# A change to a kernel

A Trainium2 kernel in raw Bass. Each change is traced through the code before it is run; then its result is given, and at the end why.

## The inputs

From the reference program:

~~~python
D_MODEL = 1024
BATCH = 1
SEQ = 512
DEPTH = 1
CHUNK = 64
Q_BLOCK = 128
SB_WIDTH = D_MODEL // 2
SB_HEAD_DIM = 64
SB_HEADS = SB_WIDTH // SB_HEAD_DIM
ML_WIDTH = D_MODEL - SB_WIDTH
ML_HEADS = 4
ML_HEAD_DIM = ML_WIDTH // ML_HEADS
MIX_WIDTH = SB_WIDTH + ML_WIDTH
CONV_WIDTH = 4
IN_SIZES = (SB_WIDTH, SB_WIDTH, SB_WIDTH, 2 * ML_WIDTH, ML_WIDTH, ML_WIDTH, ML_HEADS, ML_HEADS)
IN_WIDTH = 3 * SB_WIDTH + 4 * ML_WIDTH + 2 * ML_HEADS
PEER_HEADS = 8
PEER_NKEYS = 128
PEER_EXPERTS = PEER_NKEYS * PEER_NKEYS
PEER_TOPK = 16
PEER_QDIM = 256
PEER_HALF = PEER_QDIM // 2
PEER_TOKEN_BLOCK = 128
N_MOD = 6
EPS = 1e-6
DEPTH_2 = 2
N_META = 16
EPS_2 = 1e-5
N_A_LAYERS = DEPTH_2 // 2
N_B_LAYERS = DEPTH_2 - N_A_LAYERS
DIFF_HEAD_DIM = 64
DIFF_HEADS = D_MODEL // (2 * DIFF_HEAD_DIM)
DIFF_V_DIM = 2 * DIFF_HEAD_DIM
ROPE_THETA = 500000.0
ROT_DIM = DIFF_HEAD_DIM // 4
MLA_HEADS = D_MODEL // 64
MLA_NOPE = 64
MLA_ROPE = 32
MLA_V = 64
Q_LORA = 3 * D_MODEL // 8
CONV_W = 3
def setup_inputs(seed=0):
    out = dict(first_inputs(seed))
    for name, value in second_inputs(seed + 1).items():
        if name != "x":
            out[name + "_2"] = value
    return out
def setup_inputs(seed=0):
    import zlib
    import numpy as np
    out = dict(_drawn_inputs(seed))
    spreads = {}
    factors = {'g_norm1': 3.521,
     'b_igate': 64.0,
     'g_q_sb': 5.896,
     'g_k_sb': 5.667,
     'g_out_sb': 3.327,
     'g_out_ml': 4.29,
     'a_lambda_q1_2': 8.0,
     'a_sub_norm_2': 3.963,
     'kv_norm_2': 8.0,
     'kv_a_norm_2': 8.0,
     'b_attn_norm_2': 8.0,
     'b_q_a_norm_2': 8.0,
     'ffn_norm_2': 3.373,
     'ffn_conv_b_2': 8.0,
     'final_norm_2': 8.071}
    for name, (base, spread) in spreads.items():
        noise = np.random.default_rng([zlib.crc32(name.encode()), seed]).standard_normal(out[name].shape)
        drawn = base * np.exp(spread * noise) if base else spread * noise
        out[name] = __import__('jax').numpy.asarray(drawn.astype(out[name].dtype))
    for name, factor in factors.items():
        out[name] = (out[name] * factor).astype(out[name].dtype)
    return out
~~~

## The kernel

This version passes the check below. Parts that the changes do not touch are left out, as marked.

~~~python
from contextlib import ExitStack
import math
import numpy as np
import concourse.bass as bass
from concourse import mybir
F32 = mybir.dt.float32
F32R = mybir.dt.float32r
U32 = mybir.dt.uint32
BF16 = mybir.dt.bfloat16
ALU = mybir.AluOpType
ACT = mybir.ActivationFunctionType
AX = mybir.AxisListType.X
P = 128
D = 1024
DC = D // P
SEQ = 512
META = 16
L = META + SEQ
HALF = L // 2
TB = SEQ // P
BANK = 512
SB_HEADS, SB_DIM = 8, 64
ML_HEADS, ML_DIM = 4, 128
CONV1 = 4
PEER_HEADS, NKEYS, TOPK = 8, 128, 16
QH = 2 * PEER_HEADS
NSEL = PEER_HEADS * TOPK
DIFF_HEADS, DIFF_DIM, DIFF_V = 8, 64, 128
MLA_HEADS, NOPE, ROPE, MLA_V = 16, 64, 32, 64
QK_MLA = NOPE + ROPE
Q_LORA, KV_LORA = 384, 256
QC, KVC = Q_LORA // P, KV_LORA // P
QK_TILES = 2 * DC
KR_ROPE = 3 * QK_TILES + 3
HEAD_PAIRS = MLA_HEADS // 2
PER_ROPE = P // ROPE
ROPE_TILES = MLA_HEADS // PER_ROPE
ROPE_STEPS = 2 + PER_ROPE
DIFF_META_STEPS, DIFF_META_ACTS = 7, 3
DIFF_RECS = 3 * DIFF_HEADS * TB
D_UNITS = DIFF_HEADS * TB
D_PAIRS = 2 * D_UNITS
D_FF = 2816
FC = D_FF // P
CONV2 = 3
CHUNK = 64
EPS1, EPS2 = 1e-6, 1e-5
LAM_INIT = 0.8 - 0.6 * math.exp(-0.3 * 0)
BIG = 1e30
LOWEST = -3.0e38
SLOT = 1024
RING = 4
STAGES = [("qk_sb", 2), ("v_sb", 1), ("qk_ml", 2), ("v_ml", 1),
          ("o_ml", 1),
          ("w_out", 2), ("peer_q", 4), ("experts_u", 16), ("experts", 48), ("v_diff", 2), ("qk_diff", 4), ("o_diff", 2),
          ("ffn0", 12), ("mla", 4), ("o_mla", 2), ("ffn1", 12)]
TURN = {}
_t = 0
for _n, _k in STAGES:
    TURN[_n] = _t
    _t += _k
TURNS = _t
FFN_PARTS = (6, 6, 6, 4)
FFN_FIRST = (0, 6, 12, 18)
LIVE = 12
HALVES = 2 * RING
PASS_UNITS = 12
PRODUCTS = ("A11", "A22", "S1", "A12", "S2", "S4", "S3")
SUMS = ("S1", "S2", "S4", "S3")
KEPT = ("A11", "S1", "S2", "S3")
def ffn_units():
# ... lines 72 to 85 stand in the diff
    return units
FFN_UNITS = ffn_units()
NUNITS = len(FFN_UNITS)
UNIT = {u: m for m, u in enumerate(FFN_UNITS)}
OUT_SLOTS = DC * FC // 8
TAIL_SLOT = 3 * PASS_UNITS // 2
RING_SLOTS = 2 * FC + OUT_SLOTS - TAIL_SLOT
ADDS = len(FFN_PARTS) * DC
LATER = NUNITS - RING_SLOTS
VEC = {}
VECS = [("b_ada", 6 * DC), ("g_norm1", DC), ("conv_w", DC * CONV1), ("g_q_sb", 1), ("g_k_sb", 1),
        ("g_out_sb", 4), ("g_out_ml", 4), ("g_norm2", DC), ("b_igate", 1), ("b_fgate", 1),
        ("w_gates", DC * 36), ("a_attn_norm", DC), ("lambdas", 4), ("a_sub_norm", 1), ("kv_norm", DC),
        ("kv_a_norm", KVC), ("b_attn_norm", DC), ("b_q_a_norm", QC), ("ffn_norm", 2 * DC),
        ("ffn_conv_w", 2 * FC * CONV2), ("ffn_conv_b", 2 * FC), ("final_norm", DC), ("eps", 2)]
NVEC = 0
for _n, _k in VECS:
    VEC[_n] = NVEC
    NVEC += _k
CONST = {}
NCONST = 0
for _n, _k in [("ones", P), ("ident", P), ("ones64", P), ("sums", 2 * P), ("iota", P),
               ("late", P), ("hidden", P), ("pick_head", ML_HEADS * P), ("first_half", P), ("lowest", CHUNK)]:
    CONST[_n] = NCONST
    NCONST += _k
TABLE = {"cos": 0, "sin": L, "swap": 2 * L}
NTABLE = 2 * L + P
TILES = 64
GATHERED = P
ND = SEQ - GATHERED
DB = ND // P
STEP = 32
STEPS = ND // STEP
BATCH = 4
GROUP = 2 * BATCH
QUAD = 4 * STEP
GBUFS = 6
SCALED = 4
DOT_STEPS = NSEL // 8
LOG_SEQ = 9
PADS = 5
ROW_MINS = 2
ROW_STEPS = ROW_MINS + LOG_SEQ + 3
MAX_STEPS = LOG_SEQ + 2
class Norm:
    squares = 0
    groups = 0
    sums = 0
    uses = 0
    adds = 0
    def __init__(self, groups, tokens, bank=None, merged=None):
        self.chunks = groups
        self.T = tokens
        self.bank = bank
        self.merged = merged
        self.q0, self.g0 = Norm.squares, Norm.groups
        self.s0, self.u0, self.a0 = Norm.sums, Norm.uses, Norm.adds
        n = sum(len(g) for g in groups)
        Norm.squares += n
        Norm.groups += len(groups)
        Norm.sums += n if merged is None else 1
        Norm.uses += len(groups) if merged is None else 0
# ... lines 148 to 159 left out
def build(nc, c_d, ada_d, stream, ffn_out_d, consts_d, vecs_d, tables_d, x_d, keys_d, u_rows, v_rows, chunks_d, act_d, gates_d, out_d):
    with ExitStack() as ctx:
# ... lines 162 to 359 left out
        def part_of(f):
            return next(p for p in reversed(range(len(FFN_PARTS))) if f >= FFN_FIRST[p])
        def gated_at(f):
            p = part_of(f)
            return p % 2 * (LIVE // 2) + f - FFN_FIRST[p]
        def half_of(w, m):
            return w[:, m % HALVES // 2, m % 2 * BANK:(m % 2 + 1) * BANK]
        def out_block(o, i):
            p = o // PASS_UNITS
            n = 4 * (o - p * PASS_UNITS) + i
            return p, n // FFN_PARTS[p], n % FFN_PARTS[p]
        def out_unit(p, t):
            n = FFN_PARTS[p]
            return UNIT["out", p * PASS_UNITS + (t * n + n - 1) // 4]
# ... lines 374 to 379 left out
        def out_buffer(q):
            return q % 2 if q >= PASS_UNITS else 0
# ... lines 382 to 385 left out
        def raw_half(k, m):
            kind, i = FFN_UNITS[m]
            if kind in SUMS:
                return s_sum[k][SUMS.index(kind)]
            if kind == "out":
                q = i // 2
                src = out_raw[k][out_buffer(q)] if q < TAIL_SLOT else ring[:, (2 * FC + q - TAIL_SLOT) % RING, :]
                return src[:, i % 2 * BANK:(i % 2 + 1) * BANK]
            s = (2 * i + (kind == "A22")) % RING
            return ring[:, s, BANK:] if kind in ("A12", "A22") else ring[:, s, 0:BANK]
# ... lines 396 to 403 left out
        def sb_seen(g, s):
            qs = [q for q in SB_QUERIES[g] if q >= s]
            first = SB_SLOTS[g].index((s, qs[0]))
# ... lines 407 to 418 left out
        M_UNITS = [(2 * pr + e, b) for pr in range(HEAD_PAIRS) for b in range(TB) for e in range(2)]
# ... lines 420 to 599 left out
        def turns(eng, n, body):
# ... lines 601 to 603 left out
            elif n > 2:
# ... lines 605 to 608 left out
        def norm_sums(pe, n, lhsT, only=None):
            k = 0
            for g, group in enumerate(n.chunks):
                gi = n.g0 + g
                dst = ms_psum(n, gi)
                for j, _ in enumerate(group):
# ... lines 615 to 664 left out
        def norm_rstd(act, n, src, scale, eps, ready=None, behind=None):
            k = 0
            for g in range(len(n.chunks) + 1):
                if g < len(n.chunks):
                    for _ in n.chunks[g]:
                        norm_square(act, n, src, k, ready)
                        k += 1
                if g:
                    norm_root(act, n, g - 1, scale, eps)
                    if behind is not None:
                        behind(g - 1)
# ... lines 676 to 745 left out
        def span(eng, lo, hi, body):
# ... lines 747 to 751 left out
            elif hi > lo:
# ... lines 753 to 774 left out
            if pr % 2:
                eng.wait_ge(slot_used, used(MLA_TURN, Q_SLOT + pr // 2))
            else:
                eng.wait_ge(head_made, 16 + pr // 2 + 1)
        def query_pair(pr):
            return (3 + pr) % 4
        def value_rows(i):
            b = i % 5
            return (0, META) if b == 0 else (META + (b - 1) * P, META + b * P)
        def unit0(k):
            return TURN[f"ffn{k}"] * RING + k * LATER
        def y_count(k, c):
            return k * 3 * (DC // 2) + 3 * (c // 2) + c % 2 + 1
        def t_count(k, j, i):
            return k * 4 * (DC // 2) + 4 * j + i + 1
        def ring_loads(k, j):
            return 16 * (TURN[f"ffn{k}"] + j // RING + 1)
        def out_loads(k, q):
            first = (15, 3)[out_buffer(q)] * k
            return 16 * (first + (q + 1 if q < PASS_UNITS else 13 + (q - PASS_UNITS) // 2 if q % 2 == 0 else (q - 13) // 2 + 1))
        def raw_loaded(eng, k, m):
            kind, i = FFN_UNITS[m]
            if kind in SUMS:
                eng.wait_ge(s_added, k * 4 * FC + 4 * i + SUMS.index(kind) + 1)
            elif kind == "out" and i // 2 < TAIL_SLOT:
                eng.wait_ge(out_in[out_buffer(i // 2)], out_loads(k, i // 2))
            else:
                j = 2 * FC + i // 2 - TAIL_SLOT if kind == "out" else 2 * i + (kind == "A22")
                eng.wait_ge(slot_loaded[j % RING], ring_loads(k, j))
        block = ctx.enter_context(nc.Block())
        @block.sync
        def _(sp):
            for s in range(RING):
                if s == 2:
                    sp.dma_start(const[:, 0:P], consts_d[:, 0:P]).then_inc(x_in, 16)
                    sp.dma_start(vec[:, :], vecs_d).then_inc(const_in, 16)
                    sp.wait_ge(ada_in[3], 16)
                sp.dma_start(ring[:, s, :], stream[s]).then_inc(slot_loaded[s], 16)
            def load_turns(first, end):
                with sp.Fori(first, end) as i:
                    for s in range(RING):
                        sp.wait_ge(lo_ready, i * RING + (s + 1 - RING + ahead(first)))
                        sp.dma_start(ring[:, s, :], stream[bass.ds(i * RING + s, 1), :, :]
                                     .rearrange("o p n -> (o p) n")).then_inc(slot_loaded[s], 16)
            def released(j):
                if j >= 2 * FC:
                    return UNIT["out", 2 * (TAIL_SLOT + j - 2 * FC) + 1] + 1
                return UNIT[("S3", "A22")[j % 2], j // 2] + 1
            def load_ring(k, j):
                if j < RING:
                    sp.wait_ge(lo_ready, used(ffn_behind(k), j))
                else:
                    sp.wait_ge(lo_ready, unit0(k) + released(j - RING))
                sp.dma_start(ring[:, j % RING, :], stream[TURN[f"ffn{k}"] * RING + j]).then_inc(slot_loaded[j % RING], 16)
            def load_out(k, q):
                if q == 0:
                    sp.wait_ge(slot_used, used(ffn_behind(k), RING - 1))
                elif q == PASS_UNITS + 1:
                    sp.wait_ge(slot_used, unit0(k) + UNIT["out", 2 * PASS_UNITS - 1] + 1)
                else:
                    before = q - 1 if q <= PASS_UNITS else q - 2
                    sp.wait_ge(lo_ready, unit0(k) + UNIT["out", 2 * before + 1] + 1)
# ... lines 837 to 852 stand in the diff
            load_ffn(0)
            for s in range(RING):
                sp.wait_ge(lo_ready, unit0(0) + released(2 * FC + s))
                sp.dma_start(ring[:, s, :], stream[MLA_TURN * RING + s]).then_inc(slot_loaded[s], 16)
            load_turns(MLA_TURN + 1, TURN["ffn1"])
            load_ffn(1)
        @block.tensor
        def _(pe):
            def three(h, w):
                return (w[0], h[0]), (w[0], h[1]), (w[1], h[0])
            def weights(s, lo, hi):
                return w_hi[:, s, lo:hi], w_lo[:, s, lo:hi]
            def part1(s, c, bank):
                h = h_hi[:, c, META:L], h_lo[:, c, META:L]
                for p, (w, v) in enumerate(three(h, weights(s, c * P, (c + 1) * P))):
                    last = pe.matmul(ps[:, bank, :], w, v, start=c == 0 and p == 0, stop=c == DC - 1 and p == 2)
                return last
            def tile1(name, turn, s, bank, between=None):
                split_wait(pe, name, turn, s)
                for c in range(DC):
                    last = part1(s, c, bank)
                    if c == DC - 1:
                        last.then_inc(slot_used, 1)
                    if between is not None:
                        between(c)
            def first_tiles(name, sp, part, between=None):
                for s in range(2):
                    split_wait(pe, name, TURN[name], s)
                for c in range(DC):
                    pe.wait_ge(h_split, sp.q0 + c + 1)
                    for s in range(2):
                        last = part(s, c, s)
                        if c == DC - 1:
                            last.then_inc(slot_used, 1)
                    if between is not None:
                        between(c)
            pe.wait_ge(x_in, 32)
            norm_sums(pe, n_in1, ones)
            first_tiles("qk_sb", s_in1, part1)
            for c in range(DC):
                o = VEC["w_gates"] + 36 * c
                for p in range(2):
                    part = (h_hi, h_lo)[p][:, c, META:L].bitcast(F32)
                    last = pe.matmul(ps[0:36, 4, :], vec[:, o:o + 36], part,
                                     start=c == 0 and p == 0, stop=c == DC - 1 and p == 1)
            last.then_inc(gates_ready, 1)
            pe.wait_ge(later_in, 16)
            tile = 0
            for name, n in (("qk_sb", 2), ("v_sb", 1), ("qk_ml", 2), ("v_ml", 1), ("o_ml", 1)):
                if name.startswith("v"):
                    pe.wait_ge(win_taken, tile)
                    for s in range(RING):
                        split_wait(pe, name, TURN[name], s)
                        for b in range(TB):
                            for j in range(2):
                                c = 2 * s + j
                                t = slice(META + b * P, META + (b + 1) * P)
                                h = h_hi[:, c, t], h_lo[:, c, t]
                                for p, (w, v) in enumerate(three(h, weights(s, j * BANK, (j + 1) * BANK))):
                                    last = pe.matmul(ps[:, b, :], v, w, start=c == 0 and p == 0,
                                                     stop=c == DC - 1 and p == 2)
# ... lines 914 to 933 left out
            def sb_scores(u):
# ... lines 935 to 942 left out
                def masked(e, s):
                    at_z = sb_at(e, SB_SLOTS[g].index((s, s)))
# ... lines 945 to 957 left out
            def sb_between(u):
# ... lines 959 to 961 left out
                for i, (s, q) in enumerate(slots):
                    out = blocks(ps[:, 3 + i // 2, i % 2 * 2 * P:(i % 2 + 1) * 2 * P])
                    for j in range(s, q + 1):
                        for k, part in enumerate((sp_hi, sp_lo)):
                            last = pe.matmul(out, sums_r[:, 0 if j == s else 1, :],
                                             both_heads(part[:, u % 2, :], slots.index((j, q))),
# ... lines 968 to 993 left out
            for h in range(SB_HEADS):
# ... lines 995 to 1007 left out
                elif h <= ML_HEADS:
# ... lines 1009 to 1014 left out
                elif h % 2:
# ... lines 1016 to 1031 left out
            for h in range(ML_HEADS):
# ... lines 1033 to 1038 left out
                elif h >= 2:
# ... lines 1040 to 1096 left out
            def tile_u(name, turn, s, bank, between=None):
                split_wait(pe, name, turn, s)
                for c in range(DC):
# ... lines 1100 to 1102 left out
                    if between is not None:
                        between(c)
            def early_tile(j, s, between=None):
                wait(pe, gelu_done, j * RING + (s - 1))
                tile_u("experts_u", j + TURN["experts_u"], s, 4 + s % 2, between=between)
# ... lines 1108 to 1172 left out
            for c in range(DC):
                for b in range(TB):
                    if b:
                        pe.wait_ge(y_kept, 2 * b)
                    elif T_BANKS[c] not in (4, 5):
# ... lines 1178 to 1188 left out
            def tile2(name, turn, s, pair, src=(h_hi, h_lo), spans=((0, HALF), (HALF, L)), between=None):
                split_wait(pe, name, turn, s)
                for c in range(DC):
                    if between and c == 3:
                        between()
# ... lines 1194 to 1211 left out
            def project(t):
                if t == 0:
                    pe.wait_ge(v_taken, 4)
                elif t == 1:
                    pe.wait_ge(v_taken, 10)
                elif t == 2:
# ... lines 1218 to 1220 left out
                tile2("qk_diff", TURN["qk_diff"] + t // RING, t % RING, qk_tile(t)[1],
                      between=(lambda: rotate(t - 1)) if t in (1, 2) else None)
# ... lines 1223 to 1299 left out
            units = [(h, b) for h in range(DIFF_HEADS) for b in range(TB)]
            def d_scores(u):
                h, b = units[u]
# ... lines 1303 to 1308 left out
                for m in range(2):
                    r = slice(64 * m, 64 * m + 64)
                    maps.append(score_parts(D_SCORES[b] + 2 * m, qk_d[r, h, META + b * P:META + (b + 1) * P],
# ... lines 1312 to 1317 left out
            def d_turn(u):
                pe.wait_ge(a_ready, u + 1)
                wait(pe, aT_kept, 2 * u)
                turn_probs(6, D_SCORES[units[u][1]], prob[:, u % 3, 0, :], units[u][1]).then_inc(a_turned, 1)
            def d_out(u):
                h, b = units[u]
# ... lines 1324 to 1333 left out
            n = len(units)
# ... lines 1335 to 1340 left out
            for u in range(n + 3):
                h, b = units[u] if u < n else (DIFF_HEADS, 0)
# ... lines 1343 to 1345 left out
                elif h == D_LAST and b == 1:
# ... lines 1347 to 1365 left out
            def ffn(k, n, sp):
                halves = FFN_HALVES[k]
                width = halves[0][1] - halves[0][0]
                U0, C0, F0 = unit0(k), k * len(KEPT) * FC, k * FC
# ... lines 1370 to 1388 left out
                def out_part(m, o):
                    w = half_of(w_hi, m), half_of(w_lo, m)
                    for i in range(4):
                        p, t, j = out_block(o, i)
                        f = FFN_FIRST[p] + j
# ... lines 1394 to 1407 left out
                for m, (kind, f) in enumerate(FFN_UNITS):
# ... lines 1409 to 1412 left out
                    elif kind == "S1":
                        wait(pe, a_joined, 2 * F0 + 2 * f)
                        product(m, BANK_C, lambda j: tokens(2 * j, 1), even, True, False)
                    elif kind == "A12":
                        wait(pe, a_joined, 2 * F0 + 2 * f - 1)
                        product(m, BANK_B, lambda j: tokens(2 * j + 1, 0), odd, True, True)
                    elif kind == "S2":
                        pe.wait_ge(p_kept, C0 + 4 * f + 1)
                        product(m, bank_a(f), combined(1), mixed_halves, False, False)
                    elif kind == "S4":
                        pe.wait_ge(p_kept, C0 + 4 * f + 2)
                        product(m, BANK_C, lambda j: tokens(2 * j + 1, 1), odd, False, True)
                    elif kind == "S3":
                        pe.wait_ge(p_kept, C0 + 4 * f + 3)
                        product(m, bank_a(f), combined(0), mixed_halves, False, False)
                    elif kind == "A22":
# ... lines 1429 to 1432 left out
                    if m == UNIT["S2", 0]:
# ... lines 1434 to 1458 left out
            for pr in range(HEAD_PAIRS):
                if pr == 0:
                    pe.wait_ge(rope_step, 3 * QK_TILES + 2)
                elif pr == 1:
                    pe.wait_ge(ln_done, n_ckv.rooted)
                elif pr == 2:
                    pe.wait_ge(lat_taken, 6)
                elif pr == 3:
# ... lines 1467 to 1504 left out
            for pr in range(HEAD_PAIRS):
                if pr == 0:
                    pe.wait_ge(vm_taken, 8)
                elif pr in (1, 2):
                    pe.wait_ge(rope_step, KR_ROPE + ROPE_STEPS * (pr + 1) + 2)
                elif pr == 3:
# ... lines 1511 to 1538 left out
            units = M_UNITS
            n = len(units)
            def m_scores(u):
                h, b = units[u]
# ... lines 1543 to 1547 left out
            def m_turn(u):
                pe.wait_ge(a_ready, D_UNITS + u + 1)
                wait(pe, aT_kept, D_PAIRS + 2 * (u - 1))
                turn_probs(5 + u % 2, m_bank(u), probm[:, u % 3, :], units[u][1]).then_inc(a_turned, 1)
            def m_out(u):
                h, b = units[u]
# ... lines 1554 to 1581 left out
        def _(act):
# ... lines 1583 to 1618 left out
            for name, n in (("qk_sb", 8), ("v_sb", 4), ("qk_ml", 8), ("v_ml", 4), ("o_ml", 4)):
# ... lines 1620 to 1623 left out
                for t in range(n):
# ... lines 1625 to 1631 left out
                    elif name == "qk_ml" and t < TB:
# ... lines 1633 to 1900 left out
            def v_copy(dst, half, done, taken, banks, scales=None):
                act.wait_ge(slot_used, done)
                for b in range(5):
                    r = META if b == 0 else P
                    to, src = dst[0:r, b, half * BANK:(half + 1) * BANK], ps[0:r, banks(b), :]
                    if scales is None:
                        act.activation(to, src, ACT.Copy).then_inc(taken, 1)
                    else:
                        act.activation(to, src, ACT.Identity, scale=scales[0:r, b:b + 1]).then_inc(taken, 1)
# ... lines 1910 to 1934 left out
            units = [(h, b) for h in range(DIFF_HEADS) for b in range(TB)]
            n = len(units)
            def d_probs(u):
                b = units[u][1]
# ... lines 1939 to 1945 left out
            for u in range(n + 3):
                if u < n:
                    h, b = units[u]
# ... lines 1949 to 1956 left out
                if 2 <= u < n + 2:
                    act.wait_ge(a_turned, u - 1)
                    wait(act, av_done, u - 3)
                    b = units[u - 2][1]
                    keep(aT, u % 2, b, 6, D_SCORES[b], aT_kept)
                if u >= 3 and units[u - 3][1] == TB - 1:
                    act.wait_ge(av_done, u - 2)
                    act.activation(o_d[:, units[u - 3][0], META:L], ps[:, 7, :], ACT.Copy).then_inc(o_taken, 1)
# ... lines 1965 to 1986 left out
            def out_chunks(name, k, n, sp):
# ... lines 1988 to 2006 left out
                for t in range(DC):
# ... lines 2008 to 2010 left out
                        split_next(act, name, 0, t)
                    elif t < DC - 1:
                        half_high(k, 2 * (t - RING))
                        half_high(k, 2 * (t - RING) + 1)
                chunk(DC - 1)
                half_high(k, HALVES - 2)
                half_high(k, HALVES - 1)
            out_chunks("o_diff", 0, n_ffn0, s_ffn0)
            def ffn(k, n, after):
                (lo1, hi1), (lo2, hi2) = FFN_HALVES[k]
                width, first = hi1 - lo1, META if k else 0
                U0, F0 = unit0(k), k * FC
                def keep_product(kind, f):
                    if kind == "A11":
                        wait(act, a_joined, 2 * F0 + 2 * f - 1)
                    elif kind == "S1":
                        wait(act, b_joined, F0 + f)
                    elif kind == "S2":
                        wait(act, a_joined, 2 * F0 + 2 * f)
                    else:
                        wait(act, ffn_gated, 2 * F0 + 2 * f)
                    bank = BANK_C if kind == "S1" else bank_a(f)
                    act.activation(kept[k][:, KEPT.index(kind), 0:width], ps[:, bank, 0:width], ACT.Copy).then_inc(p_kept, 1)
                def first_tap(f):
                    w = VEC["ffn_conv_w"] + FC * CONV2 * k + CONV2 * f
                    act.wait_ge(a_taken, F0 + f + 1)
                    wait(act, gated_split, F0 + f - 1)
                    act.activation(u_ffn[:, f % 2, first:], a_pad[:, f % 2, first:L], ACT.Identity,
                                   bias=col("ffn_conv_b", FC * k + f), scale=vec[:, w:w + 1]).then_inc(fconv_step, 1)
                def silu(f):
                    u = u_ffn[:, f % 2, first:]
                    act.wait_ge(fconv_step, 4 * F0 + 4 * f + 3)
                    act.activation(u, u, ACT.Silu).then_inc(fsilu_done, 1)
                def high_gated(f):
                    p = part_of(f)
                    act.wait_ge(ffn_gated, 2 * F0 + 2 * f + 2)
                    if p >= 2:
                        act.wait_ge(slot_used, U0 + UNIT["out", (p - 1) * PASS_UNITS - 1] + 1)
                    act.activation(gated_hi[k][gated_at(f)][:, first:], u_ffn[:, f % 2, first:], ACT.Copy)\
                        .then_inc(gated_hi_done, 1)
                def chunk(t):
                    ready = ffn_added, added(k, len(FFN_PARTS) - 1, t)
                    if k == 0:
                        scaled_high(act, s_lat, t, col("kv_norm", t), ready)
                    merged_square(act, after, t, ready)
                last = FC - 1
                taken = 0
                for m, (kind, f) in enumerate(FFN_UNITS):
                    act.wait_ge(slot_used, U0 + m + 1)
                    if kind in KEPT:
                        keep_product(kind, f)
                    if m == UNIT["S2", 0]:
                        norm_root(act, n, 0, 1.0 / D, 1)
                    if m + HALVES < NUNITS:
                        half_high(k, m + HALVES)
                    elif k == 0 and m >= NUNITS - 5 and (m - NUNITS) % 2:
                        split_slot(act, MLA_TURN, (m + 5 - NUNITS) // 2)
                        if m == NUNITS - 1:
                            split_slot(act, MLA_TURN, RING - 1)
                    if kind == "S3":
                        first_tap(f)
                    elif kind == "A22":
# ... lines 2073 to 2079 stand in the diff
                        taken += 1
                for t in range(taken, DC):
                    chunk(t)
                exp_log(act)
            ffn(0, n_ffn0, n_lat)
            act.wait_ge(ffn_added, ADDS)
            act.dma_start(table, tables_d[:, 1, :]).then_inc(tables_in, 16)
            for c in range(DC):
                scaled_high(act, s_hq, c, col("b_attn_norm", c), (ffn_added, ADDS), hq_hi)
            norm_root(act, n_lat, 0, 1.0 / D, 1)
            def next_slots(first, end):
                for k in range(first, end):
                    split_next(act, "mla", k // RING, k % RING)
            def high_latent(n, src, dst, chunks):
                act.wait_ge(normed, n.done)
                for c in range(chunks):
                    act.activation(dst[:, c, :], src[:, c, :], ACT.Copy).then_inc(h_hi_ready, 1)
            next_slots(0, 2)
            act.wait_ge(lat_taken, 2)
            norm_rstd(act, n_ckv, lambda c: ckv[:, c, :], 1.0 / KV_LORA, 1)
            next_slots(2, 4)
            high_latent(n_ckv, ckv, ckv_hi, KVC)
            next_slots(4, 5)
            act.wait_ge(lat_taken, 6)
            norm_rstd(act, n_cq, lambda c: cq[:, c, :], 1.0 / Q_LORA, 1)
            next_slots(5, 6)
            for pr in range(HEAD_PAIRS):
                if pr == 4:
                    high_latent(n_cq, cq, cq_hi, QC)
                keys_made(act, pr)
                act.activation(split(k_m[0:NOPE, 2 * pr, :]), ps[0:NOPE, 2 * (pr % 4):2 * (pr % 4) + 2, 0:HALF], ACT.Copy)\
                    .then_inc(even_taken, 1)
                if pr % 4 == 3:
                    next_slots(6 + pr // 4, 7 + pr // 4)
            for t in range(ROPE_TILES):
                rope_made(act, t)
                act.activation(split(raw_m[:, t, :]), pair(t), ACT.Copy).then_inc(qraw_taken, 1)
                if t % 2:
                    next_slots(ROPE_SLOT + t // 2, ROPE_SLOT + t // 2 + 1)
            for i in range(10):
                value_made(act, i)
                lo, hi = value_rows(i)
                half = i // 5
                act.activation(v_m[0:hi - lo, i % 5, half * BANK:(half + 1) * BANK], ps[0:hi - lo, 4 + i % 4, :], ACT.Copy)\
                    .then_inc(vm_taken, 1)
                if i % 5 == 4:
                    next_slots(V_SLOT + half, V_SLOT + half + 1)
            for pr in range(HEAD_PAIRS):
                query_made(act, pr)
                act.activation(split(q_m[0:NOPE, 2 * pr, :]), ps[0:NOPE, 2 * query_pair(pr):2 * query_pair(pr) + 2, 0:HALF],
                               ACT.Copy).then_inc(even_taken, 1)
                if pr % 2:
                    next_slots(Q_SLOT + pr // 2, Q_SLOT + pr // 2 + 1)
            scale = QK_MLA ** -0.5
            def m_meta(step):
                if step == 0:
                    act.wait_ge(meta_step, DIFF_META_STEPS + 2)
                    act.activation(pmm[0:META, :, :], pmm[0:META, :, :], ACT.Exp, scale=scale).then_inc(meta_act, 1)
                elif step == 1:
                    act.wait_ge(a_turned, D_UNITS + 1)
                    act.activation(amTm[0:META, :, :], ps[0:META, 5, 0:256].rearrange("p (a b) -> p a b", b=META), ACT.Copy)\
                        .then_inc(meta_act, 1)
                elif step == 2:
# ... lines 2143 to 2146 left out
            units = M_UNITS
            n = len(units)
            for u in range(n + 3):
                m_meta(u)
                if u < n:
                    h, b = units[u]
# ... lines 2153 to 2158 left out
                if 2 <= u < n + 2:
# ... lines 2160 to 2162 left out
                    keep(aTm, (u - 2) % M_BUFS, units[u - 2][1], 5 + u % 2, m_bank(u - 2), aT_kept)
# ... lines 2164 to 2178 left out
        def _(pool):
# ... lines 2180 to 2221 left out
        def _(dve):
# ... lines 2223 to 2552 left out
            def take_rows(count):
                for _ in range(count):
# ... lines 2555 to 2568 left out
                    elif s == 0:
# ... lines 2570 to 2659 left out
            def rope_parts(t):
                dst, _, banks = qk_tile(t)
# ... lines 2662 to 2706 left out
            units = [(h, b) for h in range(DIFF_HEADS) for b in range(TB)]
            n = len(units)
            scale = DIFF_DIM ** -0.5
            def d_max(u):
                b = units[u][1]
# ... lines 2712 to 2719 left out
            def d_combine(v):
                W = META + (units[v][1] + 1) * P
# ... lines 2722 to 2729 left out
            for u in range(n + 1):
                h, b = units[u] if u < n else (DIFF_HEADS, 0)
# ... lines 2732 to 2759 left out
            def weight_sum(k, kind, f):
                S0, i = k * 4 * FC + 4 * f, SUMS.index(kind)
                a, b = (ring[:, (2 * f + j) % RING, :] for j in range(2))
                dst = s_sum[k]
                for j in range(2):
                    dve.wait_ge(slot_loaded[(2 * f + j) % RING], ring_loads(k, 2 * f + j))
                if f:
                    dve.wait_ge(lo_ready, unit0(k) + UNIT[kind, f - 1] + 1)
                if kind == "S1":
                    last = dve.tensor_tensor(dst[0], b[:, 0:BANK], b[:, BANK:], ALU.add)
                elif kind == "S2":
                    dve.wait_ge(s_added, S0 + 1)
                    last = dve.scalar_tensor_tensor(dst[1], dst[0], -1.0, a[:, 0:BANK], ALU.mult, ALU.subtract)
                elif kind == "S4":
                    dve.wait_ge(s_added, S0 + 2)
                    last = dve.tensor_tensor(dst[2], a[:, BANK:], dst[1], ALU.subtract)
                else:
                    last = dve.tensor_tensor(dst[3], a[:, 0:BANK], b[:, 0:BANK], ALU.add)
                last.then_inc(s_added, 1)
            def out_add(name, k, n, sp):
# ... lines 2780 to 2805 left out
                for t in range(DC):
# ... lines 2807 to 2811 left out
                    if t == 3:
                        for kind in SUMS:
                            weight_sum(k, kind, 0)
            def ffn(k, n, after):
                (lo1, hi1), (lo2, hi2) = FFN_HALVES[k]
                width, first = hi1 - lo1, META if k else 0
                U0, C0, F0 = unit0(k), k * len(KEPT) * FC, k * FC
                c1, c4, c2, c3 = (kept[k][:, i, 0:width] for i in range(4))
                def join_a(f, half):
                    dst = a_pad[:, f % 2, CONV2 - 1:]
                    if half == 0:
                        dve.wait_ge(slot_used, U0 + UNIT["A12", f] + 1)
                        dve.wait_ge(p_kept, C0 + 4 * f + 1)
                        dve.tensor_tensor(dst[:, lo1:hi1], ps[:, BANK_B, 0:width], c1, ALU.add).then_inc(a_joined, 1)
                    else:
                        dve.wait_ge(slot_used, U0 + UNIT["S4", f] + 1)
                        dve.wait_ge(p_kept, C0 + 4 * f + 3)
                        dve.tensor_tensor(dst[:, lo2:hi2], ps[:, BANK_C, 0:width], c2, ALU.add).then_inc(a_joined, 1)
                def norm_a(f):
                    a = a_pad[:, f % 2, CONV2 - 1 + lo1:CONV2 - 1 + hi2]
                    dve.wait_ge(a_joined, 2 * F0 + 2 * f + 2)
                    dve.tensor_tensor(a, a, r_tok[:, lo1:hi2], ALU.mult).then_inc(a_taken, 1)
                def taps(f):
                    u, a = u_ffn[:, f % 2, first:], a_pad[:, f % 2, first:]
                    for j in range(1, CONV2):
                        w = VEC["ffn_conv_w"] + FC * CONV2 * k + CONV2 * f + j
                        dve.wait_ge(fconv_step, 4 * F0 + 4 * f + j)
                        dve.scalar_tensor_tensor(u, a[:, j:j + L - first], vec[:, w:w + 1], u, ALU.mult, ALU.add)\
                            .then_inc(fconv_step, 1)
                def join_b(f):
                    dve.wait_ge(p_kept, C0 + 4 * f + 4)
                    dve.tensor_tensor(c3, c3, c4, ALU.add).then_inc(b_joined, 1)
                def gate(f):
                    u = u_ffn[:, f % 2, :]
                    dve.wait_ge(fsilu_done, F0 + f + 1)
                    dve.tensor_tensor(u[:, first:], u[:, first:], r_tok[:, first:], ALU.mult).then_inc(fconv_step, 1)
                    dve.wait_ge(fconv_step, 4 * F0 + 4 * f + 4)
                    dve.wait_ge(b_joined, F0 + f + 1)
                    dve.scalar_tensor_tensor(u[:, lo2:hi2], c3, -1.0, u[:, lo2:hi2], ALU.mult, ALU.mult).then_inc(ffn_gated, 1)
                    dve.wait_ge(slot_used, U0 + UNIT["A22", f] + 1)
                    start = max(first, lo1)
                    dve.scalar_tensor_tensor(u[:, start:hi1], ps[:, bank_a(f), start - lo1:width], -1.0, u[:, start:hi1],
                                             ALU.mult, ALU.mult).then_inc(ffn_gated, 1)
                def low_gated(f):
                    dve.wait_ge(gated_hi_done, F0 + f + 1)
                    i = gated_at(f)
                    dve.tensor_tensor(gated_lo[k][i][:, first:], u_ffn[:, f % 2, first:], gated_hi[k][i][:, first:], ALU.subtract)\
                        .then_inc(gated_split, 1)
                def add_out(p, t):
                    dve.wait_ge(slot_used, U0 + out_unit(p, t) + 1)
                    wait(dve, ffn_added, added(k, p, t) - DC if p else 0)
                    to = out_tokens(k, x[:, t, :])
                    dve.tensor_tensor(to, to, out_banks(k, p, t), ALU.add).then_inc(ffn_added, 1)
                weight_sum(k, "S1", 1)
                weight_sum(k, "S2", 1)
                dve.wait_ge(rstd_ready, n.rooted)
                if k == 0:
                    dve.memset(a_pad[:, :, 0:CONV2 - 1], 0.0).then_inc(pads_zeroed, 1)
                    dve.wait_ge(pads_zeroed, PADS + 1)
                for f in range(FC):
                    if f:
                        gate(f - 1)
                    if f + 1 < FC:
                        weight_sum(k, "S4", f + 1)
                        weight_sum(k, "S3", f + 1)
                    join_a(f, 0)
                    if f:
                        low_gated(f - 1)
                    for p, t in outs_within(UNIT["S2", f], UNIT["S4", f]):
# ... lines 2881 to 2893 stand in the diff
                    add_out(p, t)
                    if p == len(FFN_PARTS) - 1:
                        if k == 0:
                            scaled_low(dve, s_lat, t, col("kv_norm", t))
                        if t:
                            merged_add(dve, after, t)
            out_add("o_diff", 0, n_ffn0, s_ffn0)
            ffn(0, n_ffn0, n_lat)
            def lat_take(k):
                dve.wait_ge(slot_used, used(MLA_TURN, k))
                dst = ckv[:, k, :] if k < 2 else kr_raw if k == 2 else cq[:, k - 3, :]
                banks = (2, 3, 0, 2, 3, 2)[k]
                dve.tensor_tensor(split(dst), pair(banks), split(r_tok), ALU.mult).then_inc(lat_taken, 1)
            def low_latent(sp, src, parts, chunks):
                for c in range(chunks):
                    low_part(dve, sp, c, src[:, c, :], 0, parts=parts)
            for c in range(DC):
                scaled_low(dve, s_hq, c, col("b_attn_norm", c), hq_hi, hq_lo)
            dve.wait_ge(rstd_ready, n_lat.rooted)
            for k in range(4):
                lat_take(k)
            norm_apply(dve, n_ckv, lambda c: ckv[:, c, :], lambda c: col("kv_a_norm", c), lambda c: ckv[:, c, :])
            low_latent(s_ckv, ckv, (ckv_hi, ckv_lo), KVC)
            lat_take(4)
            dve.wait_ge(tables_in, 32)
            dve.tensor_tensor(kr, kr_raw, tab("cos"), ALU.mult).then_inc(rope_step, 1)
            dve.wait_ge(rot_ready, QK_TILES + 1)
            dve.wait_ge(rope_step, 3 * QK_TILES + 1)
            dve.tensor_tensor(split(kr_raw), pair(0), split(tab("sin")), ALU.mult).then_inc(rope_step, 1)
            dve.wait_ge(rope_step, 3 * QK_TILES + 2)
            dve.tensor_tensor(kr, kr, kr_raw, ALU.add).then_inc(rope_step, 1)
            lat_take(5)
            norm_apply(dve, n_cq, lambda c: cq[:, c, :], lambda c: col("b_q_a_norm", c), lambda c: cq[:, c, :])
            def odd_half(dst, pr, banks):
                dve.tensor_copy(split(dst[NOPE:P, 2 * pr + 1, :]), ps[NOPE:P, 2 * banks:2 * banks + 2, 0:HALF])\
                    .then_inc(odd_taken, 1)
            for pr in range(HEAD_PAIRS):
                if pr == 4:
                    low_latent(s_cq, cq, (cq_hi, cq_lo), QC)
                keys_made(dve, pr)
                odd_half(k_m, pr, pr % 4)
            dve.wait_ge(rope_step, KR_ROPE)
            for j, rows in enumerate((slice(NOPE, NOPE + ROPE), slice(0, ROPE))):
                dve.tensor_copy(k_m[rows, j:MLA_HEADS:2, :], kr[rows, :].unsqueeze(1).broadcast_to([ROPE, HEAD_PAIRS, L]))                    .then_inc(kr_copied, 1)
            def query_rope(t):
                step = KR_ROPE + ROPE_STEPS * t
                raw, tmp = raw_m[:, t, :], tmp_m[:, t % 2, :]
                dve.wait_ge(rot_ready, QK_TILES + 1 + t + 1)
                if t >= 2:
                    dve.wait_ge(rope_step, step - ROPE_STEPS)
                dve.tensor_tensor(split(tmp), pair(t % 2), split(tab("sin")), ALU.mult).then_inc(rope_step, 1)
                dve.tensor_tensor(raw, raw, tab("cos"), ALU.mult).then_inc(rope_step, 1)
                dve.wait_ge(rope_step, step + 2)
                for j in range(PER_ROPE):
                    h = PER_ROPE * t + j
                    rows = slice(NOPE, NOPE + ROPE) if h % 2 == 0 else slice(0, ROPE)
                    r = slice(ROPE * j, ROPE * j + ROPE)
                    dve.tensor_tensor(q_m[rows, h, :], raw[r, :], tmp[r, :], ALU.add).then_inc(rope_step, 1)
            for t in range(ROPE_TILES):
                query_rope(t)
            for pr in range(HEAD_PAIRS):
# ... lines 2955 to 2969 left out
            units = M_UNITS
            n = len(units)
            scale = QK_MLA ** -0.5
            for u in range(n + 1):
                if u < n:
                    b = units[u][1]
# ... lines 2976 to 2981 left out
                if u:
                    v = u - 1
                    p = probm[:, v % 3, 0:META + (units[v][1] + 1) * P]
# ... lines 2985 to 3011 left out
def kernel(**inp):
# ... lines 3013 to 3024 left out
    def ffn_slots(k):
        w = feature_slots(a["ffn_w_in_2"][k])
        w = w.reshape(2 * FC, P, DC // 2, 2, P).transpose(0, 1, 3, 2, 4).reshape(2, FC, P, SLOT)
        up = w.transpose(1, 0, 2, 3).reshape(2 * FC, P, SLOT)
        down = a["ffn_w_out_2"][k].reshape(FC, P, DC, P)
        blocks = [down[f, :, t] for p, n in enumerate(FFN_PARTS) for t in range(DC) for f in range(FFN_FIRST[p], FFN_FIRST[p] + n)]
        down = np.stack(blocks, 0).reshape(OUT_SLOTS, DC, P, P).transpose(0, 2, 1, 3).reshape(OUT_SLOTS, P, SLOT)
        return np.concatenate([up, down[TAIL_SLOT:]], 0), down[:TAIL_SLOT]
# ... lines 3033 to 3065 left out
    put("ffn_conv_w", a["ffn_conv_w_2"].reshape(2, CONV2, FC, P).transpose(3, 0, 2, 1).reshape(P, 2 * FC * CONV2))
# ... lines 3067 to 3138 left out
~~~

## The check

Each version is built for the chip and then run in the instruction-level simulator with its race detector on. The run must end, and the outputs must be finite and agree with the reference within bounds. A version can fail by a data race, a semaphore race, a deadlock, NaN or inf, wrong values, a read of memory that it has not written, or a refusal by the build. The simulator fills memory that was never written with NaN and refuses most reads of bytes that still belong to an earlier tile.

## Change 1, to the kernel above

~~~diff
--- before.py
+++ after.py
@@ -72,14 +72,11 @@
     units, out = [], 0
     for f in range(FC):
         units += [("A11", f)] + ([("A22", f - 1)] if f else []) + [("S1", f), ("A12", f), ("S2", f)]
-        between, behind = (0, 0) if f < 6 else (1, 1) if f < 18 else (2, 1) if f < FC - 1 else (0, 1)
-        for _ in range(between):
-            units.append(("out", out))
-            out += 1
         units += [("S4", f), ("S3", f)]
-        for _ in range(behind):
-            units.append(("out", out))
-            out += 1
+        if f in FFN_FIRST[1:]:
+            for _ in range(PASS_UNITS):
+                units.append(("out", out))
+                out += 1
     units.append(("A22", FC - 1))
     for o in range(out, DC * FC // 4):
         units.append(("out", o))
@@ -837,16 +834,18 @@
                 sp.dma_start(out_raw[k][out_buffer(q)], ffn_out_d[k * TAIL_SLOT + q])\
                     .then_inc(out_in[out_buffer(q)], 16)
             def load_ffn(k):
-                taken = 0
                 load_ring(k, 0)
                 for f in range(FC):
-                    load_ring(k, 2 * f + 1)
-                    load_ring(k, 2 * f + 2)
-                    while taken < TAIL_SLOT and UNIT["out", 2 * taken] < UNIT["S3", f] + 2:
-                        load_out(k, taken)
-                        taken += 1
-                for q in range(taken, TAIL_SLOT):
-                    load_out(k, q)
+                    if f - 1 not in FFN_FIRST[1:]:
+                        load_ring(k, 2 * f + 1)
+                        load_ring(k, 2 * f + 2)
+                    if f in FFN_FIRST[1:]:
+                        q = (FFN_FIRST.index(f) - 1) * PASS_UNITS // 2
+                        load_out(k, q)
+                        load_ring(k, 2 * f + 3)
+                        load_ring(k, 2 * f + 4)
+                        for i in range(1, PASS_UNITS // 2):
+                            load_out(k, q + i)
                 for j in range(2 * FC + 1, RING_SLOTS):
                     load_ring(k, j)
             load_turns(1, TURN["ffn0"])
@@ -2073,7 +2072,7 @@
                         silu(f)
                     elif kind == "A12" and f:
                         high_gated(f - 1)
-                    elif m == UNIT["A22", last] + 1:
+                    if m == UNIT["A22", last]:
                         high_gated(last)
                     while taken < DC - 2 and m > UNIT["A22", last] and out_unit(3, taken + 1) <= m:
                         chunk(taken)
@@ -2881,13 +2880,16 @@
                         add_out(p, t)
                     join_a(f, 1)
                     norm_a(f)
-                    if f + 2 < FC:
+                    if f + 2 < FC and f not in FFN_FIRST[1:]:
                         weight_sum(k, "S1", f + 2)
                         weight_sum(k, "S2", f + 2)
                     taps(f)
                     join_b(f)
                     for p, t in outs_within(UNIT["S3", f], UNIT["A11", f + 1] if f + 1 < FC else UNIT["A22", f]):
                         add_out(p, t)
+                    if f in FFN_FIRST[1:]:
+                        weight_sum(k, "S1", f + 2)
+                        weight_sum(k, "S2", f + 2)
                 gate(FC - 1)
                 low_gated(FC - 1)
                 for p, t in outs_within(UNIT["A22", FC - 1], NUNITS):
~~~

### Trace

1. Hunks.
 - `ffn_units`: output units are regrouped, 12 after S3 of f = 6, 12, 18.
 - `load_ffn`: the order of ring loads (`slot_loaded`) and of `out_raw` loads (`out_in`) on the sync queue changes.
 - ACT `ffn`: `high_gated(last)` moves to m == UNIT["A22", 21].
 - DVE `ffn`: for f = 6, 12, 18 the S1/S2 `weight_sum` of f+2 (buffer `s_sum`, semaphore `s_added`) moves behind the `add_out` loop.

2. Unit numbers. f = 0 takes 0..5, and each later f takes 7.
 - Block 6: A11 41, A22(5) 42, S1 43, A12 44, S2 45, S4 46, S3 47, then out 0..11 at 48..59.
 - Block 7 starts at 60 and block 12 at 95 (S3 101), with out 12..23 at 102..113.
 - Block 13 starts at 114 and block 18 at 149 (S3 155), with out 24..35 at 156..167.
 - Block 19 starts at 168 and block 21 at 182 (S3 188). A22(21) is 189, and out 36..43 are 190..197.
 - NUNITS = 22*7 + 44 = 198, as before, so `LATER`, `unit0` and the MLA slot splits at m = 193, 195, 197 keep their numbers. Units 192/193 still sit in slot 0, which `split_slot(act, MLA_TURN, 0)` takes after 193 is used.

3. Is every ring slot loaded once, in order? f = 0..5 load 1..12 after 0. f = 6 loads 13, 14, then 15, 16 inside the special branch, and f = 7 is skipped. f = 8 loads 17, 18, and so on. f = 12 gives 25..28, f = 18 gives 37..40, f = 20 gives 41, 42, f = 21 gives 43, 44. The tail loop loads 45..47 (RING_SLOTS = 48). Output loads are q = 0..5, 6..11, 12..17, with TAIL_SLOT = 18. Each appears once and ascending, so `out_loads` counts (buffer 0: 15 per k, buffer 1: 3 per k) still hold.

4. Does the sync queue block itself at f = 6? Ring 14 waits lo_ready 41 and `load_out(0)` waits only on the turn behind. Ring 15 waits A22(5), value 43, and ring 16 waits S3(6), value 48. Unit 47's high half is made by ACT at m = 39. ACT needs output 0 first at m = 40 (unit 48), and q = 0 was issued before rings 15 and 16. Load 1 waits for value 50 (unit 49, split at m = 41) and is needed at m = 42. Load 5 waits for 58. Ring 17 then waits for A22(6), value 62, split at m = 53. Every prerequisite lies behind its consumer.

5. Middle and last group. `load_out(6)` waits out 11 (unit 59), long past. Ring 28 waits for 102, and load 11 waits for out 21 (unit 111), value 112. For f = 18, load 12 waits out 23 (unit 113). Load 13 waits `slot_used` through out 23. Loads 14..17 wait outs 25, 27, 29, 31, values 158, 160, 162, 164. Ring 41 waits A22(18) = 169, value 170, whose high half comes at m = 161. `out_raw` reuse is therefore ordered by the consuming split: `sp.wait_ge(lo_ready, unit0(k) + UNIT["out", 2 * before + 1] + 1)`.

6. Could the moved sum come too late for ACT? S1(8) is unit 69, so ACT asks for it at m = 61 in `raw_loaded`, before `silu(6)`. DVE reaches it after all eight adds of pass 0. `out_unit(0, 7)` is out (42+5)//4 = 11, unit 59, and the adds need no unit after 59. Up to m = 60 ACT asks only for units through 68. S1(7), unit 62, was summed in iteration 5; S4(7) and S3(7), 65 and 66, early in iteration 6. Unit 67 uses ring 16 and unit 68 uses ring 15. No cycle appears.

7. Can the moved sum itself finish? It waits for ring 16 and 17. Ring 17 needs value 62, reached through ACT at m = 53. Its own `lo_ready` waits are S1(7) + 1 = 63 (m = 54) and S2(7) + 1 = 65 (m = 56). PE has already passed 59 when the adds are over. At f = 18 the matching numbers are S1(20) = 177, asked for at m = 169; ring 41 at m = 161; S2(19) = 172 at m = 164. PE is past 167 by then. Leaving the sum ahead of the adds would have put those waits before bank release; the move removes that.

8. Is the count order of `s_added` kept? Iteration f gives S4(f+1), S3(f+1), then S1(f+2), S2(f+2), and the moved pair still precedes S4(f+2) of the next iteration. The largest special f+2 is 20, below 22. `s_sum` reuse stays behind the `lo_ready` wait on UNIT[kind, f-1], and S2 still waits on S1 through `s_added`.

9. Do the output units find their gated tiles? Pass 0 reads f = 0..5. `high_gated(5)` runs at m = 44 and `low_gated(5)` in iteration 6 after `join_a(6, 0)`, neither of which needs unit 48. Passes 1 and 2 repeat this with 11 and 17. PE's exact waits in `out_part` are left out. For reuse, `high_gated(12)` waits out 11 and `high_gated(18)` waits out 23, both past. Part 3 uses tiles 6..9, which pass 1 has finished reading.

10. Tail. out 36 is pass 3, t = 0, blocks n = 0..3, so it needs f = 18..21. The former trigger, m == 190, would make ACT wait for PE's unit 190, which would itself need `high_gated(21)`. The new one is m = 189. There `silu(21)` comes first in the `elif`, then `high_gated(21)` waits `ffn_gated` for f = 21. `gate(21)` needs `fsilu_done`, `b_joined` (S3(21) kept at m = 188) and unit 189 used, all available. `half_high(197)` is also issued at m = 189 before it, so no later split is held up.

11. Tail weights: units 190..197 use rings 44..47, asked for at m = 182..189. Ring 47 waits value 190 for A22(21), split at m = 181. `chunk(0)` runs at m = 191 and waits for the add of unit 190. DVE reaches that add after `low_gated(21)`, so it is satisfied.

12. Are all adds still made? All outs lie in (S3 f, A11 f+1) for the three groups or after A22(21). Both intervals are still walked by `outs_within`, whose body is left out. The order is p-major, so `added(k, p, t) - DC` is met. While DVE does `taps(6)` and `join_b(6)`, PE may stall on output banks, but `first_tap(6)` at m = 47 and `keep_product("S3", 6)` need only units through 47.

13. For f = 6, 12, 18 `taps` now directly follows `norm_a`. Its read of `a_pad` is held by `dve.wait_ge(fconv_step, 4 * F0 + 4 * f + j)`, where the first tap comes from ACT after `a_taken`. No ordering was lent by the removed neighbours. No new operand shapes or buffers arise.

14. Weighing: no printed line shows a cycle, lost count or unordered overwrite. The riskiest new access is the S1(f+2) sum behind the adds. It is closed by ring 17's load depending only on unit 61, split at m = 53, and by ACT first asking at m = 61. The remaining doubt is the omitted waits in PE's `out_part` and the Pool stream. The forecast is a pass.

Verdict before the run: it passes the check (chance of passing: 87 in 100).

### Result

The version passed the check. It also gave the right result on a Trainium2 chip.

## Why change 1 passed

A near version deadlocked:

~~~text
DeadlockException: Deadlock detected!
simulate(): machine quiescent with 19 timeline(s) still parked — deadlock:
  core 0 I-158: parked on SemWait { wait: SyncWait { sync_type: semaphore, id: 118, ant_name: Some("lo_ready"), wait_mode: sem_ge_imm, wait_value: Some(390), wait_reg: None }, receive_overhead_ns: 0 }
  core 0 I-19508: parked on SemWait { wait: SyncWait { sync_type: semaphore, id: 234, ant_name: Some("s_added"), wait_mode: sem_ge_imm, wait_value: Some(25), wait_reg: None }, receive_overhead_ns: 8 }
[cut]
~~~

From that version to this one:

~~~diff
--- before.py
+++ after.py
@@ -835,14 +835,16 @@
                     .then_inc(out_in[out_buffer(q)], 16)
             def load_ffn(k):
-                taken = 0
                 load_ring(k, 0)
                 for f in range(FC):
-                    load_ring(k, 2 * f + 1)
-                    load_ring(k, 2 * f + 2)
-                    while taken < TAIL_SLOT and UNIT["out", 2 * taken] < UNIT["S3", f] + 2 + PASS_UNITS:
-                        load_out(k, taken)
-                        taken += 1
-                for q in range(taken, TAIL_SLOT):
-                    load_out(k, q)
+                    if f - 1 not in FFN_FIRST[1:]:
+                        load_ring(k, 2 * f + 1)
+                        load_ring(k, 2 * f + 2)
+                    if f in FFN_FIRST[1:]:
+                        q = (FFN_FIRST.index(f) - 1) * PASS_UNITS // 2
+                        load_out(k, q)
+                        load_ring(k, 2 * f + 3)
+                        load_ring(k, 2 * f + 4)
+                        for i in range(1, PASS_UNITS // 2):
+                            load_out(k, q + i)
                 for j in range(2 * FC + 1, RING_SLOTS):
                     load_ring(k, j)
@@ -2071,5 +2073,5 @@
                     elif kind == "A12" and f:
                         high_gated(f - 1)
-                    elif m == UNIT["A22", last] + 1:
+                    if m == UNIT["A22", last]:
                         high_gated(last)
                     while taken < DC - 2 and m > UNIT["A22", last] and out_unit(3, taken + 1) <= m:
@@ -2879,5 +2881,5 @@
                     join_a(f, 1)
                     norm_a(f)
-                    if f + 2 < FC:
+                    if f + 2 < FC and f not in FFN_FIRST[1:]:
                         weight_sum(k, "S1", f + 2)
                         weight_sum(k, "S2", f + 2)
@@ -2886,4 +2888,7 @@
                     for p, t in outs_within(UNIT["S3", f], UNIT["A11", f + 1] if f + 1 < FC else UNIT["A22", f]):
                         add_out(p, t)
+                    if f in FFN_FIRST[1:]:
+                        weight_sum(k, "S1", f + 2)
+                        weight_sum(k, "S2", f + 2)
                 gate(FC - 1)
                 low_gated(FC - 1)
~~~

The easiest place to break was the single sync queue in `load_ffn`: an output load parked on `lo_ready` also holds every ring load behind it. With `ffn0` at turn 85, `unit0(0)` is 340, so the near version's `wait_value: Some(390)` is 340 + 50. That is `load_out(0, 1)`, waiting for unit 49. Its condition `< UNIT["S3", f] + 2 + PASS_UNITS` is already 50 < 54 for `taken` = 1 at f = 5, so this load stood before ring load 13.

The sum S1(6) waits for ring loads 12 and 13 and adds the two halves of 13, so `s_added` never reached 25. I-19508 is likely the ACT wait in `raw_loaded` at m = 35, which stops ACT before m = 41, where unit 49 is split. The message names no engine and no pair.

Here f = 6 issues 13 and 14, then only `load_out(k, q)` for q = 0, whose wait is on the turn behind, then `load_ring(k, 2 * f + 3)` and `load_ring(k, 2 * f + 4)`, and only afterwards load 1. Value 50 needs unit 49, split at m = 41, and everything ACT requests up to there is already queued. The deciding rule comes from the code: a wait on an in-order issuing queue must not depend on a load queued behind it.

The trace in hindsight. The forecast was right. Step 4 decided it, with step 3's load order: 13 and 14 precede load 0, 15 and 16 precede load 1, and values 41, 43, 48, 50, 58 and 62 all recount correctly. Unit numbers, NUNITS = 198 and the tail at 189 to 197 hold too. The PE waits in `out_part` (steps 9 and 10), the body of `outs_within` (step 12) and the Pool stream rested on left-out lines. The simulator pass settles them for its run, and the correct chip result is separate support. The remark in step 7 about leaving the sum ahead of the adds was not run by itself.

To carry over. When output units are regrouped and loads from two rings share one issuing queue, compute for each load the unit its wait needs, and check that every raw slot or weight sum the splitter requests before that unit is queued ahead of it.
